# A change to a kernel

A Trainium2 kernel in raw Bass for eight cores. Each change is traced through the code before it is run; then its result is given, and at the end why.

## The reference

~~~python
import jax, jax.numpy as jnp
from jax import lax
import numpy as np
D_MODEL = 1024
BATCH = 8
SEQ = 2048
DEPTH = 2
DEC_BATCH = 128
DEC_SEQ = 4
PAST_LEN = 16384
PAGE_SIZE = 128
EXPAND = 2
D_MIX = EXPAND * D_MODEL
D_A = D_MIX // 2
D_B = D_MIX - D_A
N_HEADS_A = 8
HEAD_DIM_A = D_A // N_HEADS_A
N_HEADS_B = 8
CONV_A_W = 31
CONV_B_W = 3
D_IN = 3 * D_A + 4 * D_B
RMS_EPS = 1e-6
LN_EPS = 1e-5
kernel_name = "hybrid_conformer_shortconv_decode_step"
def rmsnorm(x, g):
    xf = x.astype(jnp.float32)
    xn = xf * lax.rsqrt(jnp.mean(xf * xf, axis=-1, keepdims=True) + RMS_EPS)
    return xn.astype(x.dtype) * g
def head_layernorm(x, g, b):
    bsz, t, c = x.shape
    xf = x.astype(jnp.float32).reshape(bsz, t, N_HEADS_A, HEAD_DIM_A)
    mu = jnp.mean(xf, axis=-1, keepdims=True)
    var = jnp.mean(jnp.square(xf - mu), axis=-1, keepdims=True)
    xn = ((xf - mu) * lax.rsqrt(var + LN_EPS)).reshape(bsz, t, c)
    return xn.astype(x.dtype) * g + b
def causal_dwconv(x, buf, w):
    width, c = w.shape
    xp = jnp.concatenate([buf.astype(x.dtype), x], axis=1)
    y = lax.conv_general_dilated(
        xp, w.reshape(width, 1, c).astype(x.dtype),
        window_strides=(1,), padding='VALID',
        dimension_numbers=('NWC', 'WIO', 'NWC'),
        feature_group_count=c)
    new_buf = xp[:, xp.shape[1] - (width - 1):, :]
    return y, new_buf
def hybrid_layer(x, buf_a, buf_b, norm_g, w_in, conv_a_w, conv_a_b, ln_a_g, ln_a_b, conv_b_w, w_out):
    h = rmsnorm(x, norm_g)
    p = jnp.einsum('btd,de->bte', h, w_in)
    splits = [D_A, 2 * D_A, 3 * D_A, 3 * D_A + D_B, 3 * D_A + 2 * D_B, 3 * D_A + 3 * D_B]
    a_val, a_gate, z_a, gb, gc, hb, z_b = jnp.split(p, splits, axis=-1)
    u = a_val * jax.nn.sigmoid(a_gate)
    ca, new_a = causal_dwconv(u, buf_a, conv_a_w)
    ca = head_layernorm(ca + conv_a_b, ln_a_g, ln_a_b)
    y_a = jax.nn.silu(ca) * jax.nn.silu(z_a)
    v = gc * hb
    cb, new_b = causal_dwconv(v, buf_b, conv_b_w)
    y_b = gb * cb * jax.nn.silu(z_b)
    y = jnp.einsum('bte,ed->btd', jnp.concatenate([y_a, y_b], axis=-1), w_out)
    return x + y, new_a, new_b
def trunk(x, bufs_a, bufs_b, norm_g, w_in, conv_a_w, conv_a_b, ln_a_g, ln_a_b, conv_b_w, w_out, final_g):
    new_as, new_bs = [], []
    for l in range(DEPTH):
        x, na, nb = hybrid_layer(x, bufs_a[l], bufs_b[l], norm_g[l], w_in[l], conv_a_w[l], conv_a_b[l],
                                 ln_a_g[l], ln_a_b[l], conv_b_w[l], w_out[l])
        new_as.append(na)
        new_bs.append(nb)
    return rmsnorm(x, final_g), jnp.stack(new_as, axis=0), jnp.stack(new_bs, axis=0)
def setup_inputs(seed: int = 0) -> dict:
    key = jax.random.key(seed)
    ks = jax.random.split(key, 14)
    f32 = jnp.float32
    x_prompt = jax.random.normal(ks[0], (BATCH, SEQ, D_MODEL), f32)
    x_sample = jax.random.normal(ks[1], (DEC_BATCH, DEC_SEQ, D_MODEL), f32)
    state_conv_a = 0.5 * jax.random.normal(ks[2], (DEPTH, DEC_BATCH, CONV_A_W - 1, D_A), f32)
    state_conv_b = 0.5 * jax.random.normal(ks[3], (DEPTH, DEC_BATCH, CONV_B_W - 1, D_B), f32)
    norm_g = 1.0 + 0.02 * jax.random.normal(ks[4], (DEPTH, D_MODEL), f32)
    w_in = jax.random.normal(ks[5], (DEPTH, D_MODEL, D_IN), f32) * D_MODEL ** -0.5
    conv_a_w = jax.random.normal(ks[6], (DEPTH, CONV_A_W, D_A), f32) * CONV_A_W ** -0.5
    conv_a_b = 0.01 * jax.random.normal(ks[7], (DEPTH, D_A), f32)
    ln_a_g = 1.0 + 0.02 * jax.random.normal(ks[8], (DEPTH, D_A), f32)
    ln_a_b = 0.01 * jax.random.normal(ks[9], (DEPTH, D_A), f32)
    conv_b_w = jax.random.normal(ks[10], (DEPTH, CONV_B_W, D_B), f32) * CONV_B_W ** -0.5
    w_out = jax.random.normal(ks[11], (DEPTH, D_MIX, D_MODEL), f32) * D_MIX ** -0.5
    final_g = 1.0 + 0.02 * jax.random.normal(ks[12], (D_MODEL,), f32)
    return {"x_prompt": x_prompt, "x_sample": x_sample,
            "state_conv_a": state_conv_a, "state_conv_b": state_conv_b,
            "norm_g": norm_g, "w_in": w_in, "conv_a_w": conv_a_w, "conv_a_b": conv_a_b,
            "ln_a_g": ln_a_g, "ln_a_b": ln_a_b, "conv_b_w": conv_b_w, "w_out": w_out,
            "final_g": final_g}
def reference(x_prompt, x_sample, state_conv_a, state_conv_b, norm_g, w_in, conv_a_w, conv_a_b,
              ln_a_g, ln_a_b, conv_b_w, w_out, final_g):
    bp = x_prompt.shape[0]
    zeros_a = jnp.zeros((DEPTH, bp, CONV_A_W - 1, D_A), x_prompt.dtype)
    zeros_b = jnp.zeros((DEPTH, bp, CONV_B_W - 1, D_B), x_prompt.dtype)
    y_prompt, new_conv_a_prompt, new_conv_b_prompt = trunk(
        x_prompt, zeros_a, zeros_b, norm_g, w_in, conv_a_w, conv_a_b, ln_a_g, ln_a_b, conv_b_w, w_out, final_g)
    y_sample, new_conv_a_sample, new_conv_b_sample = trunk(
        x_sample, state_conv_a, state_conv_b, norm_g, w_in, conv_a_w, conv_a_b, ln_a_g, ln_a_b, conv_b_w, w_out, final_g)
    return (y_prompt, y_sample, new_conv_a_prompt, new_conv_b_prompt, new_conv_a_sample, new_conv_b_sample)
~~~

## The kernel

This version passes the check below. Parts that the changes do not touch are left out, as marked.

~~~python
from contextlib import ExitStack
import numpy as np
import concourse.bass as bass
import concourse.mybir as mybir
from concourse.bass_utils import run_bass_kernel_spmd
F32 = mybir.dt.float32
BF16 = mybir.dt.bfloat16
AF = mybir.ActivationFunctionType
ALU = mybir.AluOpType
N_CORES = 8
D = 1024
DEPTH = 2
SEQ = 2048
NS = 16
DS = 4
NSD = NS * DS
T = SEQ + NSD
KC = 8
WA = 31
WB = 3
RMS_EPS = 1e-6
LN_EPS = 1e-5
BLOCKS = [(0, 424), (424, 424), (848, 424), (1272, 424), (1696, 416)]
NB = len(BLOCKS)
BW = 424
NPL = SEQ - BLOCKS[-1][0]
NW = 10
HP = 16
HQ = NPL // 2
QN = SEQ // 2
UQ = HP + QN
UHN = (WA - 1) * NS
USW = NS * (WA - 1 + DS)
NM = 4
NT = 8
RW = BW + 4 * (NM - 1)
NR = 2
NSQ = 4
VHN = (WB - 1) * NS
VSW = NS * (WB - 1 + DS)
A, B = "A", "B"
class Rot:
    def __init__(self, ids):
        self.ids = list(ids)
        self.i = 0
    def next(self):
        v = self.ids[self.i % len(self.ids)]
        self.i += 1
        return v
def weight_order():
    order, at = [], {}
# ... lines 52 to 66 left out
W_ORDER, W_AT = weight_order()
# ... lines 68 to 80 left out
W_USER = weight_user()
def plan():
# ... lines 83 to 85 left out
    def add(what, *key, at=None):
        out.append((what, key, at))
    def wload(n, gate=None):
        for _ in range(n):
            if w["loaded"] < len(W_ORDER) and w["loaded"] < w["dead"] + NW:
                add("wload", w["loaded"], at=gate)
                w["loaded"] += 1
    def wneed(i):
        wload(i - w["loaded"])
    def squares(n, b):
        for kp in range(4):
            add("sq", n, b, kp)
    def sums(n, b, bank):
        for kp in range(4):
            add("ss", n, b, kp, at=bank)
    def root(n, b):
        add("rr", n, b, at=rr.next())
    def stats(n, b, bank):
        squares(n, b)
        sums(n, b, bank)
        root(n, b)
    def apply(n, b, ks=range(KC)):
        for k in ks:
            add("ha", n, b, k)
    def final(b, ks, split=False):
        for k in ks:
            if split:
                add("fscale", b, k)
                add("fmul", b, k)
            else:
                add("fin", b, k)
            if k % 2:
                add("ystore", b, k // 2)
    def norm(n, b, ks):
        if n < DEPTH:
            apply(n, b, ks)
        else:
            final(b, ks)
    def conv(h, p, bk):
        for half in range(2):
            add("conv", h, p, half, at=bk[half])
        for half in range(2):
            add("cast", h, p, half, at=bk[half])
    bd = {}
    def mean(h, b, bank):
        add("mean", h, b, at=bank)
        add("d2", h, b, at=(bank, d2.next()))
        bd[h, b] = bank
    def var(h, b, bank):
        add("var", h, b, at=bank)
    def rstd(h, b, bank):
        add("rstd", h, b, at=(bank, 2 if b == NB - 1 else b % 2))
    tt_of = {}
    def norm_tt(h, b):
        tt_of[h, b] = tt.next()
        add("tt", h, b, at=(bd[h, b], tt_of[h, b]))
    def silu(h, b):
        add("silu", h, b, at=tt_of[h, b])
    def y(h, b):
        add("y", h, b, at=tt_of[h, b])
    th_of = {}
    def tanh(h, b, bank):
        th_of[h, b] = th.next()
        add("tanh", h, b, at=(bank, th_of[h, b]))
    def glu(h, b, bank):
        add("u", h, b, at=(bank, th_of[h, b]))
        add("copy", h, b)
# ... lines 153 to 217 left out
    def late_single(b, prev2):
        if b == 0 and prev2 is not None:
            norm_tt(prev2, 4)
            silu(prev2, 4)
    def out_block(o, b, next_bank, hook=None):
        for m in range(KC):
            bk = next_bank()
            add("out", o, b, m, at=bk)
            add("add", o, b, m, at=bk)
            if hook is not None:
                hook(m)
    def samples(h):
        j = h % 8
        w["dead"] += 3
        if j == 7:
            wload(1)
        add("samp", h, 0)
        wload(1 if j == 7 else 2)
        add("samp", h, 1)
        if j < 7:
            add("hista", h + 1)
    step_banks = ((2, 3, 1), (0, 2, 3), (1, 0, 2), (3, 1, 2), (0, 1, 0))
    def first_head():
        wneed(3)
        bk = [((0, 1, 2), (3, 4, 5))[b % 2] for b in range(NB - 1)]
        def gate(b):
            add("gate", 0, b, at=bk[b][0])
        def value_z(b):
            add("val", 0, b, at=bk[b][1])
            add("z", 0, b, at=bk[b][2])
        def evac(b):
            tanh(0, b, bk[b][0])
            glu(0, b, bk[b][1])
            add("sz", 0, b, at=bk[b][2])
        stats(0, 0, 6)
        add("cw_a", 0)
        add("cw_b")
        add("bias", at=7)
        add("cbias", at=7)
        apply(0, 0)
        gate(0)
        stats(0, 1, 7)
        apply(0, 1)
        value_z(0)
        stats(0, 2, 6)
        apply(0, 2)
        gate(1)
        value_z(1)
        evac(0)
        evac(1)
        add("cmat16")
        add("prep", 0)
        stats(0, 3, 7)
        apply(0, 3)
        gate(2)
        value_z(2)
        stats(0, 4, 6)
        evac(2)
        apply(0, 4, range(4))
        gate(3)
        value_z(3)
        add("hista", 0)
        evac(3)
        wload(1, gate=("u", 0, 3))
        sg, sv, sz = step_banks[4]
        conv(0, 0, (6, 7))
        apply(0, 4, range(4, 8))
        add("hist", 0)
        add("gate", 0, 4, at=sg)
        tanh(0, 4, sg)
        mean(0, 0, 6)
        add("val", 0, 4, at=sv)
        glu(0, 4, sv)
        mean(0, 1, 7)
        add("z", 0, 4, at=sz)
        add("sz", 0, 4, at=sz)
        var(0, 0, 4)
        var(0, 1, 5)
        rstd(0, 0, 4)
        rstd(0, 1, 5)
        add("prep", 1)
        samples(0)
    def a_step(h, b, cur, prev, prev2):
        l, j = divmod(h, 8)
        sg, sv, sz = step_banks[b]
        def extra(at):
            if h == 1 and b == 0:
                if at == 0:
                    norm_tt(0, 0)
                    norm_tt(0, 1)
                elif at == 1:
                    silu(0, 0)
                    silu(0, 1)
                elif at == 2:
                    y(0, 0)
                    y(0, 1)
            if h == 8:
                if b < 3 and at == 2:
                    apply(1, b + 2)
                if b == 0 and at == 1:
                    squares(1, 4)
                elif b == 0 and at == 3:
                    sums(1, 4, 6)
                    root(1, 4)
        pipe(0, b, cur, prev, prev2)
        extra(0)
        add("gate", h, b, at=sg)
        tanh(h, b, sg)
        pipe(1, b, cur, prev, prev2)
        late_single(b, prev2)
        extra(1)
        add("val", h, b, at=sv)
        glu(h, b, sv)
        pipe(2, b, cur, prev, prev2)
        extra(2)
        add("z", h, b, at=sz)
        add("sz", h, b, at=sz)
        pipe(3, b, cur, prev, prev2)
        extra(3)
        if b == NB - 1:
            samples(h)
        elif b == 2:
            wload((0, 2, 3, 3, 2, 3, 3, 3)[j], gate=("u", h, 2))
    pend = []
    def taps(h, b, acc):
        add("taps", h, b, at=acc)
    def flush():
        while pend:
            h, b = pend.pop(0)
            acc = ac.next()
            taps(h, b, acc)
            add("yb", h, b, at=acc)
# ... lines 350 to 376 left out
        add("cg", h, b, at=(bc, slot))
        if mid is not None:
            mid()
        if not first:
            bh = banks.next()
        add("bh", h, b, at=bh)
        if first:
            pipe(3, b, None, prev, prev - 1)
        add("v", h, b, at=(bh, slot))
        if not first:
            flush()
        pend.append((h, b))
        if last and not first:
            flush()
    add("consts")
    wload(1)
    wload(2, gate=("x", 0, 3))
    add("um")
    wload(2)
    b0_rot = ((2, 3, 6, 7, 0, 1), (0, 1, 4, 5, 6, 7, 2, 3), (0, 1, 4, 5, 2, 3), (2, 3, 4, 5, 0, 1), (0, 1, 4, 5, 6, 7, 2, 3))
    out_rot = ((0, 2, 3, 1), (1, 0, 2, 1, 0, 2, 3, 2), (3, 1, 0, 2), (0, 3, 2, 1), (2, 3, 1, 2, 3, 1, 0, 3))
    for l in range(DEPTH):
        for j in range(8):
            h = 8 * l + j
            if h == 0:
                first_head()
                continue
            prev = h - 1 if j else None
            prev2 = h - 2 if j > 1 else None
            wneed(W_AT[A, l, j] + (7 if j == 4 else 3))
            for b in range(NB):
                a_step(h, b, h, prev, prev2)
                if j == 4 and b >= 1:
                    out_block(4 * l, b - 1, Rot(out_rot[b]).next)
# ... lines 411 to 490 left out
PLAN = plan()
SIGNALS = {"taps": lambda h, b: 7 if b == NB - 1 else 3, "rr": lambda n, b: 2, "rstd": lambda h, b: 2,
           "samp": lambda h, half: 6,
           "u": lambda h, b: 4 if b == NB - 1 else 1, "v": lambda h, b: 4 if b == NB - 1 else 1}
def counts():
    table, total = {}, {}
    for what, key, _ in PLAN:
        total[what] = total.get(what, 0) + SIGNALS.get(what, lambda *k: 1)(*key)
        table[(what, *key)] = total[what]
    return table
COUNT = counts()
RR_SLOT = {key: at for what, key, at in PLAN if what == "rr"}
RR_BANK = {(key[0], key[1]): at for what, key, at in PLAN if what == "ss"}
D2_SLOT = {key: at[1] for what, key, at in PLAN if what == "d2"}
class Once:
    def __init__(self, engine):
        self.engine = engine
        self.seen = {}
    def wait_ge(self, sem, value):
        if self.seen.get(sem.num, 0) < value:
            self.engine.wait_ge(sem, value)
            self.seen[sem.num] = value
def build_nc():
    nc = bass.Bass("TRN2", target_bir_lowering=False)
    es = ExitStack()
    def din(name, shape, dt=F32):
        return nc.dram_tensor(name, list(shape), dt, kind="ExternalInput").ap()
    def dout(name, shape, dt=F32):
        return nc.dram_tensor(name, list(shape), dt, kind="ExternalOutput").ap()
# ... lines 520 to 536 left out
    def sb(name, shape, dt):
        return es.enter_context(nc.sbuf_tensor(name, list(shape), dt))
    x_sb = sb("x_sb", [128, KC, T], F32)
    h_sb = sb("h_sb", [128, KC, T], BF16)
    y_sb = sb("y_sb", [128, 4, T], BF16)
    ubuf = sb("ubuf", [128, 2, UQ], BF16)
    vsam = sb("vsam", [128, VSW], BF16)
    usam = sb("usam", [128, USW], BF16)
    rep = sb("rep", [128, NR, NT, RW], BF16)
    wsl = sb("wsl", [128, NW, 1024], BF16)
    wc = sb("wc", [128, 2, NM * NT, 32], BF16)
    um = sb("um_sb", [128, 4, 128], BF16)
    sq = sb("sq", [128, NSQ, 2, BW], BF16)
    d2 = sb("d2", [128, 2, BW], BF16)
    cb = sb("cb", [128, 2, BW], BF16)
    th_t = sb("th_t", [128, 2, BW], F32)
    sz_t = sb("sz_t", [128, 6, BW], F32)
    rstd_t = sb("rstd_t", [128, 3, BW], F32)
    tt_t = sb("tt_t", [128, 2, BW], F32)
    acc = sb("acc", [128, 2, BW], F32)
    prod = sq[:].rearrange("p a b n -> p (a b n)").bitcast(F32)[:, 0:32 * WA].rearrange("p (k n) -> p k n", k=WA)
    cbs = sb("cbs", [128, NSD], BF16)
    cmat16 = sb("cmat16", [128, 128], BF16)
    oa_t = sb("oa_t", [128, 8, WA - 1 + NSD], F32)
    ob_t = oa_t[:, :, 0:WB - 1 + NSD]
    hista = sb("hista", [128, 2, UHN + WA], F32)
    histb = sb("histb", [128, DEPTH, 8, (WB - 1) * NS], F32)
    cmat = sb("cmat_sb", [128, 160], F32)
    ones_s = sb("ones_s", [128, 128], BF16)
    ones_v = sb("ones_v", [128, 128], BF16)
    vecs = sb("vecs_sb", [128, 72], F32)
    cbias = sb("cbias", [128, 16], F32)
    cw_a = sb("cw_a_sb", [128, 8, 2 * NM * NT], F32)
    cw_b = sb("cw_b_sb", [128, DEPTH, 8, WB], F32)
    psum = es.enter_context(nc.psum_tensor("ps", [128, 8, 512], F32))
    stage_sem = {what: es.enter_context(nc.semaphore("s_" + what)) for what in dict.fromkeys(s[0] for s in PLAN)}
    def dma_sem(name):
        return es.enter_context(nc.semaphore("d_" + name))
    x_in = [[dma_sem(f"x{b}_{q}") for q in range(4)] for b in range(NB)]
    w_in = [dma_sem(f"w{i}") for i in range(NW)]
    hista_in = [dma_sem(f"hista{i}") for i in range(2)]
    rep_in = [dma_sem(f"rep{i}") for i in range(NR)]
    vecs_in, cmat_in, cwa_in, cwb_in, histb_in, um_in = [dma_sem(n) for n in ("vecs", "cmat", "cwa", "cwb", "histb", "um")]
    y_out = [dma_sem(f"y{q}") for q in range(4)]
    a_out, b_out, copy_out = dma_sem("a_out"), dma_sem("b_out"), dma_sem("copy_out")
    def done(what, *key, less=0):
        return stage_sem[what], COUNT[(what, *key)] - less
    def weight(i):
        return w_in[i % NW], 16 * (i // NW + 1)
    def copied(h, p):
        n = 3 * h + p
        return rep_in[n % NR], 128 * (n // NR + 1)
    def bank(i, n):
        return psum[:, i, 0:n]
    def sz_slot(h, b):
        return b if b < NB - 1 else NB - 1 + h % 2
    def cols(b):
        return BLOCKS[b]
    def bias_of(h):
        return cbias[:, h:h + 1]
    def finals(b):
        return [(f, b, k) for k in range(KC) for f in ("fin", "fmul") if (f, b, k) in COUNT]
    def tensor(e):
        pe = Once(e)
        emptied = {}
        def claim(bk):
            if bk in emptied:
                pe.wait_ge(*done(*emptied[bk]))
        def project(i, l, b, bk, what):
            c0, n = cols(b)
            slot = i % NW
            pe.wait_ge(*weight(i))
            claim(bk)
            for k in range(KC):
                pe.wait_ge(*done("ha", l, b, k))
                mm = e.matmul(bank(bk, n), lhsT=wsl[:, slot, k * 128:(k + 1) * 128], rhs=h_sb[:, k, c0:c0 + n],
                              start=(k == 0), stop=(k == KC - 1))
            mm.then_inc(stage_sem[what], 1)
        for what, key, at in PLAN:
            if what == "ss":
                n, b, kp = key
                nb = cols(b)[1]
                pe.wait_ge(*done("consts"))
                if kp == 0:
                    claim(at)
                pe.wait_ge(*done("sq", n, b, kp))
                for i in range(2):
                    mm = e.matmul(bank(at, nb), lhsT=ones_s[:], rhs=sq[:, kp, i, 0:nb],
                                  start=(kp == 0 and i == 0), stop=(kp == 3 and i == 1))
                mm.then_inc(stage_sem["ss"], 1)
                emptied[at] = ("rr", n, b)
            elif what == "bias":
                claim(at)
                pe.wait_ge(cmat_in, 16)
                pe.wait_ge(vecs_in, 16)
                e.matmul(psum[:, at, 0:16], lhsT=cmat[:, 0:128], rhs=vecs[:, 16:32], start=True, stop=True).then_inc(stage_sem["bias"], 1)
                emptied[at] = ("cbias",)
            elif what in ("gate", "val", "z"):
                h, b = key
                l, j = divmod(h, 8)
                project(W_AT[A, l, j] + ("gate", "val", "z").index(what), l, b, at, what)
# ... lines 638 to 643 left out
            elif what == "conv":
                h, p, half = key
                n = HQ if p == 2 else BW
                pe.wait_ge(*done("prep", h))
                pe.wait_ge(*copied(h, p))
                claim(at)
                for m in range(NM):
                    for q in range(4):
                        t, off = 4 * half + q, 4 * (NM - 1 - m)
                        mm = e.matmul(psum[32 * q:32 * q + 32, at, 0:n], lhsT=wc[:, h % 2, NM * t + m, :],
                                      rhs=rep[:, (3 * h + p) % NR, t, off:off + n],
                                      start=(m == 0), stop=(m == NM - 1), tile_position=(0, 32 * q), skip_group_check=True)
                mm.then_inc(stage_sem["conv"], 1)
                emptied[at] = ("cast", h, p, half)
            elif what == "mean":
                h, b = key
                p, single = b // 2, b == NB - 1
                n = HQ if single else BW
                pe.wait_ge(um_in, 16)
                pe.wait_ge(*done("cast", h, p, 0))
                pe.wait_ge(*done("cast", h, p, 1))
                for ph in ((0, 1) if single else (b % 2,)):
                    c = n * ph if single else 0
# ... lines 667 to 669 left out
                if single:
                    pe.wait_ge(*done("cmat16"))
                    pe.wait_ge(*done("samp", h, 1))
                    mm = e.matmul(psum[:, at, NPL:cols(b)[1]], lhsT=cmat16[:], rhs=cbs[:], start=False, stop=True, skip_group_check=True)
                mm.then_inc(stage_sem["mean"], 1)
                emptied[at] = ("tt", h, b)
            elif what == "var":
                h, b = key
                nb = cols(b)[1]
                claim(at)
                pe.wait_ge(*done("d2", h, b))
                e.matmul(bank(at, nb), lhsT=ones_v[:], rhs=d2[:, D2_SLOT[h, b], 0:nb], start=True, stop=True).then_inc(stage_sem["var"], 1)
                emptied[at] = ("rstd", h, b)
            elif what == "out":
# ... lines 684 to 687 left out
                claim(at)
                for kk in range(4):
                    pe.wait_ge(*weight(i0 + kk))
                    pe.wait_ge(*done("y" if part < 2 else "yb", 8 * l + 4 * (part % 2) + kk, b))
                for kk in range(4):
                    mm = e.matmul(bank(at, n), lhsT=wsl[:, (i0 + kk) % NW, m * 128:(m + 1) * 128], rhs=y_sb[:, kk, c0:c0 + n],
                                  start=(kk == 0), stop=(kk == 3))
                mm.then_inc(stage_sem["out"], 1)
                emptied[at] = ("add", o, b, m)
    def scalar(e):
        act = Once(e)
        root_free, th_free, sz_free, d2_free = {}, {}, {}, {}
        for what, key, at in PLAN:
            if what == "consts":
                e.dma_start(out=vecs[:], in_=vecs_d).then_inc(vecs_in, 16)
                e.dma_start(out=cmat[:], in_=cmat_d).then_inc(cmat_in, 16)
            elif what == "cw_a":
                l, = key
                if l:
                    act.wait_ge(*done("prep", 8 * l - 1))
                e.dma_start(out=cw_a[:], in_=cw_a_d[:, l]).then_inc(cwa_in, 16)
            elif what == "cw_b":
                e.dma_start(out=cw_b[:], in_=cw_b_d).then_inc(cwb_in, 16)
            elif what == "histb":
                e.dma_start(out=histb[:], in_=hist_b_d).then_inc(histb_in, 16)
            elif what == "oacopy":
                l, = key
                e.dma_start(out=oa_copy[l], in_=sa_orig[l, :, DS:WA - 1, :]).then_inc(copy_out, 16)
            elif what == "cbias":
                act.wait_ge(*done("bias"))
                e.activation(out=cbias[:], in_=psum[:, at, 0:16], func=AF.Copy).then_inc(stage_sem["cbias"], 1)
            elif what == "sq":
                n, b, kp = key
                c0, nb = cols(b)
                if n == 0:
                    act.wait_ge(x_in[b][kp], 16)
                else:
                    act.wait_ge(*done("add", 4 * n - 1, b, 2 * kp))
                    act.wait_ge(*done("add", 4 * n - 1, b, 2 * kp + 1))
                if b:
                    act.wait_ge(*done("ss", n, b - 1, kp))
                elif n:
                    act.wait_ge(*done("samp", 8 * n - 1, 1))
                e.activation(out=sq[:, kp, :, 0:nb], in_=x_sb[:, 2 * kp:2 * kp + 2, c0:c0 + nb], func=AF.Square).then_inc(stage_sem["sq"], 1)
            elif what == "rr":
                n, b = key
                nb = cols(b)[1]
                act.wait_ge(*done("ss", n, b, 3))
                for reader in root_free.get(at, ()):
                    act.wait_ge(*done(*reader))
                e.activation(out=rstd_t[:, at, 0:nb], in_=bank(RR_BANK[n, b], nb), func=AF.Ln, bias=RMS_EPS).then_inc(stage_sem["rr"], 1)
                act.wait_ge(*done("rr", n, b, less=1))
                e.activation(out=rstd_t[:, at, 0:nb], in_=rstd_t[:, at, 0:nb], func=AF.Exp, scale=-0.5).then_inc(stage_sem["rr"], 1)
                root_free[at] = [("ha", n, b, KC - 1)] if n < DEPTH else finals(b)
            elif what == "tanh":
                h, b = key
                bk, slot = at
                n = cols(b)[1]
                act.wait_ge(*done("gate", h, b))
                if slot in th_free:
                    act.wait_ge(*done(*th_free[slot]))
                e.activation(out=th_t[:, slot, 0:n], in_=bank(bk, n), func=AF.Tanh, scale=0.5).then_inc(stage_sem["tanh"], 1)
                th_free[slot] = ("u", h, b)
            elif what == "cg":
                h, b = key
                bk, slot = at
                n = cols(b)[1]
                act.wait_ge(*done("bc", h, b))
                act.wait_ge(*done(*th_free[slot]))
                e.activation(out=th_t[:, slot, 0:n], in_=bank(bk, n), func=AF.Copy).then_inc(stage_sem["cg"], 1)
                th_free[slot] = ("v", h, b)
            elif what in ("sz", "szb"):
                h, b = key
                n = cols(b)[1]
                slot = sz_slot(h, b)
                act.wait_ge(*done("z" if what == "sz" else "bz", h, b))
                if slot in sz_free:
                    act.wait_ge(*done(*sz_free[slot]))
                e.activation(out=sz_t[:, slot, 0:n], in_=bank(at, n), func=AF.Silu).then_inc(stage_sem[what], 1)
                sz_free[slot] = ("y" if what == "sz" else "yb", h, b)
            elif what == "d2":
                h, b = key
                bk, slot = at
                n = cols(b)[1]
                act.wait_ge(*done("mean", h, b))
                act.wait_ge(*done("cbias"))
                if slot in d2_free:
                    act.wait_ge(*done(*d2_free[slot]))
                e.activation(out=d2[:, slot, 0:n], in_=bank(bk, n), func=AF.Square, bias=bias_of(h)).then_inc(stage_sem["d2"], 1)
                d2_free[slot] = ("var", h, b)
            elif what == "rstd":
                h, b = key
                bk, slot = at
                n = cols(b)[1]
                act.wait_ge(*done("var", h, b))
                for reader in root_free.get(slot, ()):
                    act.wait_ge(*done(*reader))
                e.activation(out=rstd_t[:, slot, 0:n], in_=bank(bk, n), func=AF.Ln, bias=LN_EPS).then_inc(stage_sem["rstd"], 1)
                act.wait_ge(*done("rstd", h, b, less=1))
                e.activation(out=rstd_t[:, slot, 0:n], in_=rstd_t[:, slot, 0:n], func=AF.Exp, scale=-0.5).then_inc(stage_sem["rstd"], 1)
                root_free[slot] = [("tt", h, b)]
            elif what == "silu":
                h, b = key
                n = cols(b)[1]
                act.wait_ge(vecs_in, 16)
                act.wait_ge(*done("tt", h, b))
                e.activation(out=tt_t[:, at, 0:n], in_=tt_t[:, at, 0:n], func=AF.Silu,
                             scale=vecs[:, 32 + h:33 + h], bias=vecs[:, 48 + h:49 + h]).then_inc(stage_sem["silu"], 1)
            elif what == "fscale":
                b, k = key
                c0, n = cols(b)
                act.wait_ge(*done("sq", DEPTH, b, 3))
                e.activation(out=x_sb[:, k, c0:c0 + n], in_=x_sb[:, k, c0:c0 + n], func=AF.Copy,
                             scale=vecs[:, 64 + k:65 + k]).then_inc(stage_sem["fscale"], 1)
    def vector(e):
        dve = Once(e)
        tt_free, acc_free = {}, {}
        for what, key, at in PLAN:
            if what == "consts":
                e.memset(ones_s[:], 1.0 / D)
                e.memset(ones_v[:], 1.0 / 128)
                e.memset(ubuf[:, :, 0:HP], 0.0).then_inc(stage_sem["consts"], 1)
            elif what == "cmat16":
                dve.wait_ge(cmat_in, 16)
                e.tensor_scalar_mul(out=cmat16[:], in0=cmat[:, 0:128], scalar1=0.5).then_inc(stage_sem["cmat16"], 1)
            elif what == "ha":
                n, b, k = key
# ... lines 815 to 817 left out
                if n == 0:
                    dve.wait_ge(x_in[b][k // 2], 16)
                else:
                    dve.wait_ge(*done("add", 4 * n - 1, b, k))
                slot = RR_SLOT[n, b]
                e.scalar_tensor_tensor(out=h_sb[:, k, c0:c0 + nb], in0=x_sb[:, k, c0:c0 + nb], scalar=vecs[:, 8 * n + k:8 * n + k + 1],
                                       in1=rstd_t[:, slot, 0:nb], op0=ALU.mult, op1=ALU.mult).then_inc(stage_sem["ha"], 1)
            elif what == "fin":
                b, k = key
# ... lines 827 to 830 left out
                e.scalar_tensor_tensor(out=x_sb[:, k, c0:c0 + n], in0=x_sb[:, k, c0:c0 + n], scalar=vecs[:, 64 + k:65 + k],
                                       in1=rstd_t[:, slot, 0:n], op0=ALU.mult, op1=ALU.mult).then_inc(stage_sem["fin"], 1)
            elif what == "prep":
                h, = key
# ... lines 835 to 837 left out
                if h > 1:
                    dve.wait_ge(*done("conv", h - 2, 2, 1))
                e.tensor_tensor(
                    out=wc[:, h % 2, :, :].rearrange("r a (c p) -> r a c p", p=2),
                    in0=cmat[:, 128:160].rearrange("r (c p) -> r c p", p=2).unsqueeze(1).broadcast_to([128, NM * NT, 16, 2]),
                    in1=cw_a[:, j, :].rearrange("r (a p) -> r a p", p=2).unsqueeze(2).broadcast_to([128, NM * NT, 16, 2]),
                    op=ALU.mult).then_inc(stage_sem["prep"], 1)
            elif what == "hist":
                h, = key
                dve.wait_ge(hista_in[h % 2], 16 * (h // 2 + 1))
                if h:
                    dve.wait_ge(*done("samp", h - 1, 1))
                e.tensor_scalar_mul(out=usam[:, 0:UHN], in0=hista[:, h % 2, 0:UHN], scalar1=2.0).then_inc(stage_sem["hist"], 1)
            elif what == "u":
                h, b = key
# ... lines 853 to 855 left out
                q0 = HP + BW * (b // 2)
                dve.wait_ge(*done("tanh", h, b))
                dve.wait_ge(*done("val", h, b))
                if h:
                    for p in range(b // 2, min(b // 2 + 2, 3)):
                        dve.wait_ge(*copied(h - 1, p))
                if b < NB - 1:
                    e.scalar_tensor_tensor(out=ubuf[:, b % 2, q0:q0 + n], in0=th_t[:, slot, 0:n], scalar=1.0, in1=bank(bk, n),
                                           op0=ALU.add, op1=ALU.mult).then_inc(stage_sem["u"], 1)
                    continue
                hw = (WA - 1) // 2
                e.scalar_tensor_tensor(out=ubuf[:, :, q0:q0 + HQ], in0=th_t[:, slot, 0:NPL].rearrange("r (p q) -> r p q", p=2), scalar=1.0,
                                       in1=bank(bk, NPL).rearrange("r (p q) -> r p q", p=2),
                                       op0=ALU.add, op1=ALU.mult).then_inc(stage_sem["u"], 1)
                if h:
                    dve.wait_ge(*done("samp", h - 1, 1))
                e.scalar_tensor_tensor(out=usam[:, UHN:USW], in0=th_t[:, slot, NPL:n], scalar=1.0, in1=psum[:, bk, NPL:n],
                                       op0=ALU.add, op1=ALU.mult).then_inc(stage_sem["u"], 1)
                if l:
                    dve.wait_ge(b_out, 32 * l)
                e.scalar_tensor_tensor(out=oa_t[:, j, 0:hw], in0=th_t[:, slot, HQ - hw:HQ], scalar=1.0, in1=psum[:, bk, HQ - hw:HQ],
                                       op0=ALU.add, op1=ALU.mult).then_inc(stage_sem["u"], 1)
                e.scalar_tensor_tensor(out=oa_t[:, j, hw:], in0=th_t[:, slot, NPL - hw:n], scalar=1.0, in1=psum[:, bk, NPL - hw:n],
                                       op0=ALU.add, op1=ALU.mult).then_inc(stage_sem["u"], 1)
            elif what == "cast":
                h, p, half = key
                n = HQ if p == 2 else BW
                dve.wait_ge(*done("conv", h, p, half))
                if p:
                    dve.wait_ge(*done("mean", h, 2 * p - 1))
                elif h:
                    dve.wait_ge(*done("mean", h - 1, NB - 1))
                e.tensor_copy(cb[:, half, 0:n], bank(at, n)).then_inc(stage_sem["cast"], 1)
            elif what == "tt":
# ... lines 890 to 894 left out
                if slot in tt_free:
                    dve.wait_ge(*done(*tt_free[slot]))
                rs = 2 if b == NB - 1 else b % 2
                e.scalar_tensor_tensor(out=tt_t[:, slot, 0:n], in0=bank(bk, n), scalar=bias_of(h), in1=rstd_t[:, rs, 0:n],
                                       op0=ALU.add, op1=ALU.mult).then_inc(stage_sem["tt"], 1)
                tt_free[slot] = ("y", h, b)
            elif what == "y":
                h, b = key
                l, j = divmod(h, 8)
                c0, n = cols(b)
                dve.wait_ge(*done("silu", h, b))
                dve.wait_ge(*done("sz", h, b))
                o = 4 * l + j // 4
                if o:
                    dve.wait_ge(*done("out", o - 1, b, KC - 1))
                e.tensor_tensor(out=y_sb[:, j % 4, c0:c0 + n], in0=tt_t[:, at, 0:n], in1=sz_t[:, sz_slot(h, b), 0:n],
                                op=ALU.mult).then_inc(stage_sem["y"], 1)
            elif what == "add":
                o, b, m = key
                c0, n = cols(b)
                dve.wait_ge(*done("out", o, b, m))
                e.tensor_tensor(out=x_sb[:, m, c0:c0 + n], in0=x_sb[:, m, c0:c0 + n], in1=bank(at, n), op=ALU.add).then_inc(stage_sem["add"], 1)
            elif what == "astore":
                l, = key
                dve.wait_ge(*done("u", 8 * l + 7, NB - 1))
                e.tensor_scalar_mul(out=oa_t[:], in0=oa_t[:], scalar1=0.5).then_inc(stage_sem["astore"], 1)
            elif what == "bhist":
                h, = key
                dve.wait_ge(histb_in, 16)
                if h:
                    dve.wait_ge(*done("taps", h - 1, NB - 1))
                e.tensor_copy(vsam[:, 0:VHN], histb[:, h // 8, h % 8, :]).then_inc(stage_sem["bhist"], 1)
            elif what == "gbz":
# ... lines 928 to 931 left out
                dve.wait_ge(*done("szb", h, b))
                e.tensor_tensor(out=sz_t[:, slot, 0:n], in0=bank(at, n), in1=sz_t[:, slot, 0:n], op=ALU.mult).then_inc(stage_sem["gbz"], 1)
            elif what == "v":
                h, b = key
# ... lines 936 to 944 left out
                if b < NB - 1:
                    e.tensor_tensor(out=ubuf[:, b % 2, q0:q0 + n], in0=bank(bk, n), in1=th_t[:, slot, 0:n], op=ALU.mult).then_inc(stage_sem["v"], 1)
                    continue
                e.tensor_tensor(out=ubuf[:, :, q0:q0 + HQ], in0=bank(bk, NPL).rearrange("r (p q) -> r p q", p=2),
                                in1=th_t[:, slot, 0:NPL].rearrange("r (p q) -> r p q", p=2), op=ALU.mult).then_inc(stage_sem["v"], 1)
                e.tensor_tensor(out=vsam[:, VHN:], in0=psum[:, bk, NPL:n], in1=th_t[:, slot, NPL:n], op=ALU.mult).then_inc(stage_sem["v"], 1)
                dve.wait_ge(a_out, 32 * (l + 1))
                e.tensor_tensor(out=ob_t[:, j, 0:1], in0=psum[:, bk, HQ - 1:HQ], in1=th_t[:, slot, HQ - 1:HQ], op=ALU.mult).then_inc(stage_sem["v"], 1)
                e.tensor_tensor(out=ob_t[:, j, 1:], in0=psum[:, bk, NPL - 1:n], in1=th_t[:, slot, NPL - 1:n], op=ALU.mult).then_inc(stage_sem["v"], 1)
            elif what == "taps":
                h, b = key
# ... lines 956 to 959 left out
                def tap(out, v, k, step):
                    wcol = cw_b[:, l, j, k:k + 1]
                    if k == 0:
                        ins = e.tensor_scalar_mul(out=out, in0=v, scalar1=wcol)
                    else:
                        dve.wait_ge(*done("taps", h, b, less=SIGNALS["taps"](h, b) - step))
                        ins = e.scalar_tensor_tensor(out=out, in0=v, scalar=wcol, in1=out, op0=ALU.mult, op1=ALU.add)
                    ins.then_inc(stage_sem["taps"], 1)
# ... lines 968 to 990 left out
            elif what == "yb":
# ... lines 992 to 997 left out
                e.tensor_tensor(out=y_sb[:, j % 4, c0:c0 + n], in0=acc[:, at, 0:n], in1=sz_t[:, sz_slot(h, b), 0:n],
                                op=ALU.mult).then_inc(stage_sem["yb"], 1)
    def gpsimd(e):
        pool = Once(e)
        for what, key, at in PLAN:
            if what == "wload":
                i, = key
                where, l, c = W_ORDER[i]
                if at is not None and at[0] == "x":
                    pool.wait_ge(x_in[at[1]][at[2]], 16)
                elif at is not None:
                    pool.wait_ge(*done(*at))
                if i >= NW:
                    pool.wait_ge(*done(*W_USER[i - NW]))
                e.dma_start(out=wsl[:, i % NW, :], in_=(w_in_r if where == "in" else w_out_r)[l, c]).then_inc(w_in[i % NW], 16)
            elif what == "um":
                pool.wait_ge(x_in[NB - 1][3], 16)
                e.dma_start(out=um[:], in_=um_d).then_inc(um_in, 16)
            elif what == "samp":
                h, half = key
                t0 = 32 * half
                u = usam[:, t0:t0 + 32]
                if half == 0:
                    pool.wait_ge(hista_in[h % 2], 16 * (h // 2 + 1))
                    pool.wait_ge(*done("hist", h))
                    pool.wait_ge(*done("u", h, NB - 1, less=2))
                    if h % 8 == 0:
                        pool.wait_ge(*done("ss", h // 8, NB - 1, 3))
                if half or h:
                    pool.wait_ge(*done("samp", h - 1 + half, 1 - half))
                e.tensor_tensor(
                    out=prod[:, :, :], in0=bass.AP(u.tensor, u.offset, [list(u.ap[0]), [NS, WA], [1, 32]]),
                    in1=hista[:, h % 2, UHN:UHN + WA].unsqueeze(2).broadcast_to([128, WA, 32]), op=ALU.mult).then_inc(stage_sem["samp"], 1)
                n = WA
                step = 1
                while n > 2:
                    m = (n + 1) // 2
                    pool.wait_ge(*done("samp", h, half, less=6 - step))
                    e.tensor_tensor(out=prod[:, 0:n - m, :], in0=prod[:, 0:n - m, :], in1=prod[:, m:n, :], op=ALU.add).then_inc(stage_sem["samp"], 1)
                    n = m
                    step += 1
                pool.wait_ge(*done("samp", h, half, less=1))
                if h and half == 0:
                    pool.wait_ge(*done("mean", h - 1, NB - 1))
                e.tensor_tensor(out=cbs[:, t0:t0 + 32], in0=prod[:, 0, :], in1=prod[:, 1, :], op=ALU.add).then_inc(stage_sem["samp"], 1)
            elif what == "fmul":
                b, k = key
                c0, n = cols(b)
                pool.wait_ge(*done("fscale", b, k))
                pool.wait_ge(*done("rr", DEPTH, b))
                slot = RR_SLOT[DEPTH, b]
                e.tensor_tensor(out=x_sb[:, k, c0:c0 + n], in0=x_sb[:, k, c0:c0 + n], in1=rstd_t[:, slot, 0:n], op=ALU.mult).then_inc(stage_sem["fmul"], 1)
    def sync(e):
        sp = Once(e)
        for b, (c0, n) in enumerate(BLOCKS):
            for q in range(4):
                e.dma_start(out=x_sb[:, 2 * q:2 * q + 2, c0:c0 + n], in_=xT[:, 2 * q:2 * q + 2, c0:c0 + n]).then_inc(x_in[b][q], 16)
        for what, key, at in PLAN:
            if what == "copy":
# ... lines 1057 to 1062 left out
                if b % 2 == 0 and 3 * h + p >= NR:
                    hp, pp = divmod(3 * h + p - NR, 3)
                    sp.wait_ge(*done("conv", hp, pp, 1))
                for i in ((0, 1) if last else (b % 2,)):
                    for sh in range(4):
# ... lines 1068 to 1104 left out
_NC_CACHE = {}
def _get_nc():
    if "nc" not in _NC_CACHE:
        _NC_CACHE["nc"] = build_nc()
    return _NC_CACHE["nc"]
def _prep_shared(norm_g, w_in, conv_a_w, conv_a_b, ln_a_g, ln_a_b, conv_b_w, w_out, final_g):
# ... lines 1111 to 1124 left out
    um = np.zeros((4, 16, 2, 2, 2, 128), f)
# ... lines 1126 to 1129 left out
    um = um.reshape(128, 4, 128)
    cw_b = np.ascontiguousarray(np.asarray(conv_b_w, f).reshape(DEPTH, WB, 8, 128).transpose(3, 0, 2, 1))
    def pv(v):
        return np.asarray(v, f).reshape(-1, 8, 128).transpose(2, 0, 1).reshape(128, -1)
    vecs = np.ascontiguousarray(np.concatenate(
        [pv(norm_g), pv(conv_a_b), pv(ln_a_g), pv(ln_a_b), pv(np.asarray(final_g, f)[None])], axis=1))
    cmat = np.zeros((128, 160), f)
    cmat[:, 0:128] = np.eye(128, dtype=f) - f(1.0 / 128)
    cmat[:, 128:160] = 0.5 * np.tile(np.repeat(np.eye(16, dtype=f), 2, axis=1), (8, 1))
    return dict(w_in_r=w_in_r, w_out_r=w_out_r, cw_a=cw_a, cw_b=cw_b, vecs=vecs, cmat=cmat, um=um)
def _token_order():
    order = []
    for b in range(0, NB, 2):
        c0 = BLOCKS[b][0]
        c1 = c0 + 2 * BW if b + 1 < NB else SEQ
        order += list(range(c0, c1, 2)) + list(range(c0 + 1, c1, 2))
    return np.asarray(order + list(range(SEQ, T)))
# ... lines 1147 to 1195 left out
~~~

## The check

Each version is built for the chip and then run in the instruction-level simulator with its race detector on. The run must end, and the outputs must be finite and agree with the reference within bounds. A version can fail by a data race, a semaphore race, a deadlock, NaN or inf, wrong values, a read of memory that it has not written, or a refusal by the build. The simulator fills memory that was never written with NaN and refuses most reads of bytes that still belong to an earlier tile.

## Change 1, to the kernel above

~~~diff
--- before.py
+++ after.py
@@ -238,61 +238,74 @@
             add("hista", h + 1)
     step_banks = ((2, 3, 1), (0, 2, 3), (1, 0, 2), (3, 1, 2), (0, 1, 0))
     def first_head():
-        wneed(3)
-        bk = [((0, 1, 2), (3, 4, 5))[b % 2] for b in range(NB - 1)]
-        def gate(b):
-            add("gate", 0, b, at=bk[b][0])
-        def value_z(b):
-            add("val", 0, b, at=bk[b][1])
-            add("z", 0, b, at=bk[b][2])
         def evac(b):
-            tanh(0, b, bk[b][0])
-            glu(0, b, bk[b][1])
-            add("sz", 0, b, at=bk[b][2])
-        stats(0, 0, 6)
+            tanh(0, b, 4 * (b % 2))
+            glu(0, b, 1 + 4 * (b % 2))
+            add("sz", 0, b, at=2)
+            add("sz", 1, b, at=3)
+        def normalised(b):
+            if b:
+                for kp in range(2):
+                    add("sqp", b, kp)
+                for kp in range(2, 4):
+                    add("sq", 0, b, kp)
+            else:
+                squares(0, b)
+            sums(0, b, 6 + b % 2)
+            root(0, b)
+            apply(0, b)
+        def head(b):
+            add("gate", 0, b, at=4 * (b % 2))
+            add("val", 0, b, at=1 + 4 * (b % 2))
+            add("z", 0, b, at=2)
+        add("wload", 0, at=("x", 0, 0))
+        for i in (1, 2, 5):
+            add("wload", i, at=("x", 0, 3))
+        normalised(0)
+        add("cmat")
         add("cw_a", 0)
-        add("cw_b")
+        head(0)
+        normalised(1)
+        add("z", 1, 0, at=3)
+        evac(0)
+        head(1)
         add("bias", at=7)
         add("cbias", at=7)
-        apply(0, 0)
-        gate(0)
-        stats(0, 1, 7)
-        apply(0, 1)
-        value_z(0)
-        stats(0, 2, 6)
-        apply(0, 2)
-        gate(1)
-        value_z(1)
-        evac(0)
+        add("um")
+        normalised(2)
+        add("z", 1, 1, at=3)
         evac(1)
         add("cmat16")
         add("prep", 0)
-        stats(0, 3, 7)
-        apply(0, 3)
-        gate(2)
-        value_z(2)
-        stats(0, 4, 6)
+        head(2)
+        normalised(3)
+        add("z", 1, 2, at=3)
         evac(2)
-        apply(0, 4, range(4))
-        gate(3)
-        value_z(3)
+        for i in (3, 4):
+            add("wload", i, at=("x", 3, 3))
+        w["loaded"] = 6
+        head(3)
+        conv(0, 0, (0, 1))
         add("hista", 0)
+        add("hist", 0)
+        normalised(4)
+        mean(0, 0, 0)
+        add("z", 1, 3, at=3)
+        mean(0, 1, 1)
         evac(3)
+        add("cw_b")
         wload(1, gate=("u", 0, 3))
-        sg, sv, sz = step_banks[4]
-        conv(0, 0, (6, 7))
-        apply(0, 4, range(4, 8))
-        add("hist", 0)
+        sg, sv = 6, 7
         add("gate", 0, 4, at=sg)
         tanh(0, 4, sg)
-        mean(0, 0, 6)
         add("val", 0, 4, at=sv)
         glu(0, 4, sv)
-        mean(0, 1, 7)
-        add("z", 0, 4, at=sz)
-        add("sz", 0, 4, at=sz)
         var(0, 0, 4)
         var(0, 1, 5)
+        add("z", 0, 4, at=2)
+        add("sz", 0, 4, at=2)
+        add("z", 1, 4, at=3)
+        add("sz", 1, 4, at=3)
         rstd(0, 0, 4)
         rstd(0, 1, 5)
         add("prep", 1)
@@ -330,8 +343,9 @@
         glu(h, b, sv)
         pipe(2, b, cur, prev, prev2)
         extra(2)
-        add("z", h, b, at=sz)
-        add("sz", h, b, at=sz)
+        if h != 1:
+            add("z", h, b, at=sz)
+            add("sz", h, b, at=sz)
         pipe(3, b, cur, prev, prev2)
         extra(3)
         if b == NB - 1:
@@ -389,10 +403,6 @@
         if last and not first:
             flush()
     add("consts")
-    wload(1)
-    wload(2, gate=("x", 0, 3))
-    add("um")
-    wload(2)
     b0_rot = ((2, 3, 6, 7, 0, 1), (0, 1, 4, 5, 6, 7, 2, 3), (0, 1, 4, 5, 2, 3), (2, 3, 4, 5, 0, 1), (0, 1, 4, 5, 6, 7, 2, 3))
     out_rot = ((0, 2, 3, 1), (1, 0, 2, 1, 0, 2, 3, 2), (3, 1, 0, 2), (0, 3, 2, 1), (2, 3, 1, 2, 3, 1, 0, 3))
     for l in range(DEPTH):
@@ -554,6 +564,7 @@
     rstd_t = sb("rstd_t", [128, 3, BW], F32)
     tt_t = sb("tt_t", [128, 2, BW], F32)
     acc = sb("acc", [128, 2, BW], F32)
+    sz_first = y_sb[:, 2:4, :].rearrange("p a n -> p (a n)").bitcast(F32)
     prod = sq[:].rearrange("p a b n -> p (a b n)").bitcast(F32)[:, 0:32 * WA].rearrange("p (k n) -> p k n", k=WA)
     cbs = sb("cbs", [128, NSD], BF16)
     cmat16 = sb("cmat16", [128, 128], BF16)
@@ -590,6 +601,9 @@
         return psum[:, i, 0:n]
     def sz_slot(h, b):
         return b if b < NB - 1 else NB - 1 + h % 2
+    def sz_of(h, b):
+        c0, n = BLOCKS[b]
+        return sz_first[:, c0:c0 + n] if h == 1 else sz_t[:, sz_slot(h, b), 0:n]
     def cols(b):
         return BLOCKS[b]
     def bias_of(h):
@@ -619,7 +633,10 @@
                 pe.wait_ge(*done("consts"))
                 if kp == 0:
                     claim(at)
-                pe.wait_ge(*done("sq", n, b, kp))
+                if ("sq", n, b, kp) in COUNT:
+                    pe.wait_ge(*done("sq", n, b, kp))
+                else:
+                    pe.wait_ge(*done("sqp", b, kp))
                 for i in range(2):
                     mm = e.matmul(bank(at, nb), lhsT=ones_s[:], rhs=sq[:, kp, i, 0:nb],
                                   start=(kp == 0 and i == 0), stop=(kp == 3 and i == 1))
@@ -700,6 +717,9 @@
         for what, key, at in PLAN:
             if what == "consts":
                 e.dma_start(out=vecs[:], in_=vecs_d).then_inc(vecs_in, 16)
+                act.wait_ge(*done("consts"))
+                e.activation(out=th_t[:, 1, 0:1], in_=ones_s[:, 0:1], func=AF.Square)
+            elif what == "cmat":
                 e.dma_start(out=cmat[:], in_=cmat_d).then_inc(cmat_in, 16)
             elif what == "cw_a":
                 l, = key
@@ -759,8 +779,11 @@
             elif what in ("sz", "szb"):
                 h, b = key
                 n = cols(b)[1]
+                act.wait_ge(*done("z" if what == "sz" else "bz", h, b))
+                if what == "sz" and h == 1:
+                    e.activation(out=sz_of(h, b), in_=bank(at, n), func=AF.Silu).then_inc(stage_sem[what], 1)
+                    continue
                 slot = sz_slot(h, b)
-                act.wait_ge(*done("z" if what == "sz" else "bz", h, b))
                 if slot in sz_free:
                     act.wait_ge(*done(*sz_free[slot]))
                 e.activation(out=sz_t[:, slot, 0:n], in_=bank(at, n), func=AF.Silu).then_inc(stage_sem[what], 1)
@@ -907,7 +930,7 @@
                 o = 4 * l + j // 4
                 if o:
                     dve.wait_ge(*done("out", o - 1, b, KC - 1))
-                e.tensor_tensor(out=y_sb[:, j % 4, c0:c0 + n], in0=tt_t[:, at, 0:n], in1=sz_t[:, sz_slot(h, b), 0:n],
+                e.tensor_tensor(out=y_sb[:, j % 4, c0:c0 + n], in0=tt_t[:, at, 0:n], in1=sz_of(h, b),
                                 op=ALU.mult).then_inc(stage_sem["y"], 1)
             elif what == "add":
                 o, b, m = key
@@ -1011,8 +1034,15 @@
                     pool.wait_ge(*done(*W_USER[i - NW]))
                 e.dma_start(out=wsl[:, i % NW, :], in_=(w_in_r if where == "in" else w_out_r)[l, c]).then_inc(w_in[i % NW], 16)
             elif what == "um":
-                pool.wait_ge(x_in[NB - 1][3], 16)
+                pool.wait_ge(x_in[1][3], 16)
                 e.dma_start(out=um[:], in_=um_d).then_inc(um_in, 16)
+            elif what == "sqp":
+                b, kp = key
+                c0, n = cols(b)
+                xk = x_sb[:, 2 * kp:2 * kp + 2, c0:c0 + n]
+                pool.wait_ge(x_in[b][kp], 16)
+                pool.wait_ge(*done("ss", 0, b - 1, kp))
+                e.tensor_tensor(out=sq[:, kp, :, 0:n], in0=xk, in1=xk, op=ALU.mult).then_inc(stage_sem["sqp"], 1)
             elif what == "samp":
                 h, half = key
                 t0 = 32 * half
~~~

### Trace

1. The diff, hunk by hunk.
- `first_head`: new order. Head 1's z projections are brought forward (bank 3), the gate/val pairs use banks 0/1 and 4/5, z(0,b) uses bank 2, ss uses 6 + b%2, conv and mean of pair 0 use 0/1, and gate/val(0,4) use 6/7. Weights load in the order 0, 1, 2, 5, 3, 4, and `cmat`, `cw_a`, `cw_b`, `um` and `hist` move.
- `a_step`: z/sz are skipped for h = 1.
- The tail loses its early `wload`s and `um`.
- `sz_first` is an F32 view of `y_sb` rows 2 and 3; `sz_of` selects it for h = 1.
- PE ss waits on `sq` or `sqp`.
- ACT: a tiny Square into `th_t[:, 1, 0:1]`, a separate `cmat` load, and an sz branch for h = 1.
- DVE y reads `sz_of`.
- Pool: `um` waits on x_in[1][3]; new `sqp`.

2. Does the view fit? `y_sb[:, 2:4, :]` holds 2·2112 = 4224 bf16, which is 2112 F32 per partition. The last block is 1696..2112, exactly the end. The row start is 4224 elements in, so it is 4-byte aligned. sz(1,b) writes cols c0..c0+n and y(1,b) reads the same range after `done("sz", h, b)`. This closes.

3. Is a gate in `sz_first` overwritten before it is read? y(2,b) writes row 2, F32 cols c0/2..(c0+n)/2: b=0 covers 0..212, b=1 covers 212..424, b=4 covers 848..1056. These lie in blocks 0 to 2. y(3,0) covers 1056..1268 (block 2), y(3,3) covers 1692..1904 (blocks 3 and 4), and y(3,4) covers 1904..2112. Reads y(1,0..3) belong to head 2's passage. y(1,4) follows `late_single` in head 3, while y(3,·) comes in head 4. `pipe` is partly left out, so the exact y position is not visible, but tt(1,4) is printed at head 3 block 0 and the two tt slots wait on `tt_free` = y. A tt two uses later therefore waits for y(1,4). y(3,3) runs on the same strict-FIFO DVE (the Trainium skill's TensorE page calls ACT/DVE strict FIFO) after later tt and silu waits. y(0,b) and y(1,b) write rows 0 and 1, outside the view. This closes.

4. Are z and sz counts consistent? z(1,0..3) are added after normalised(1..4) and z(1,4) at the end; sz(1,0..3) are added in `evac`, and sz(1,4) at the end. The `if h != 1` removes the second set, so each key occurs once. Both PE and ACT walk PLAN order, so the cumulative counts match. Skipping `sz_free` for h = 1 leaves sz_t slots with y(0,b) as their last reader; sz(2,b) waits for that.

5. Do the PSUM banks deadlock or collide? What the gate/val/z branch records in `emptied` is in left-out lines 638–643; the readers tanh, u and sz are printed.
- Bank 2: z(0,1) needs sz(0,0), in evac(0) before head(1).
- Bank 3: z(1,1) needs sz(1,0), also in evac(0); z(1,3) needs sz(1,2).
- Banks 0/1: head(2) needs tanh/u(0,0). conv(0,0) needs tanh/u(0,2), from evac(2). mean(0,0) at 0 and mean(0,1) at 1 wait both casts.
- Banks 4/5: head(3) needs tanh/u(0,1). var needs tanh/u(0,3), from evac(3).
- Banks 6/7: ss(2) needs rr(0,0); bias at 7 needs rr(0,1); ss(3) needs cbias; ss(4) needs rr(0,2); gate(0,4) at 6 needs rr(0,4); val at 7 needs rr(0,3).
Every drain stands earlier in PLAN than the claim.

6. Does the handover to head 1 hold? Banks 0 and 1 now stay full until tt(0,0) and tt(0,1) in `extra(0)`. `step_banks[0]` is (2, 3, 1): gate(1,0) claims sz(0,4), val(1,0) claims sz(1,4), and the z on bank 1 is gone. gate(1,1) at bank 0 and gate(1,2) at bank 1 come after the tt entries. The open question is `pipe(0, 0, ...)`, before `extra(0)`: a conv on bank 0 or 1 with its cast ahead of tt on DVE would deadlock. The body is left out, but printed steps and `out_rot` occupy 0–3 during A steps, so its convs likely use 4–7. Not fully provable from printed lines; a small risk remains.

7. Is `sqp` ordered? Each waits x_in[b][kp] and ss(0,b-1,kp), the last reader of that sq slot. PE selects `done("sqp", b, kp)` where no sq key exists: b = 1..4, kp = 0, 1. ACT writes only kp 2 and 3 there. samp(0) reuses the bytes as `prod` after ss(0,4,3); sq(1,0) waits samp(7,1). Operands are SBUF on GPSIMD, and each Q7 core stays on its own partitions, so this is legal. x_sb is rewritten only by add, downstream of rr, ss and hence sqp.

8. Does Pool stall? Order: wload 0 (x 0,0), 1, 2, 5 (x 0,3), sqp(1), um, sqp(2), sqp(3), wload 3, 4 (x 3,3), sqp(4), wload 6 (u(0,3)), samp(0). z(1,0) needs weight 5, already queued. sqp(b) needs only ss(b-1), which precedes any use of weights 3 and 4. No cycle.

9. Do weight counts hold? `w["loaded"] = 6` matches 0..5 loaded. Weight 6 follows, then 7 and 8 in samples(0) with dead 3: total 9, one ahead of the former 8. The cap `dead + NW` remains, and later loads wait `W_USER`. If W_USER[5] is z(1,4), as the left-out `weight_user` should give, it now occurs sooner. Closes on the printed lines.

10. Is the warm-up Square safe? It waits `consts`, so ones_s is written. It writes th_t slot 1 without an increment; tanh(0,1) rewrites it. Between them ACT waits its own rr increment (`less=1`) from a later instruction of the same FIFO, so the write has finished. No reader sees it.

11. Constants and history. `cmat` loads on ACT after rr(0,0); bias and cmat16 wait cmat_in, and cmat16 precedes prep(0) on DVE. um is waited for by mean. cw_b's reader wait is in left-out lines, but its DMA still precedes every B block. hist(0) follows `hista` in PLAN and waits hista_in; SP's earlier copies need only u(0,0..2). It writes usam 0..480, u(0,4) the rest.

12. Does conv(0,0) run too early? It waits `copied(0, 0)`, blocks 0 and 1 only, and prep(0). copy(0,4) reuses rep slot 0 and needs conv(0,0,1), placed before glu(0,4). On DVE, cast(0,0) waits conv, whose inputs u(0,0) and u(0,1) are earlier. d2(0,0) and d2(0,1) on ACT precede tanh(0,3), and their means depend only on those casts and on um. Slots rr then rstd go through `root_free`. No cycle.

13. Weighing: no fault follows from a printed line. The riskiest new access is `sz_first` inside `y_sb`, closed by the order of y(1,4) before y(3,3) through `tt_free`. The residual doubt is the unseen bank use in `pipe`. The forecast is that the check will be passed.

Verdict before the run: it passes the check (chance of passing: 83 in 100).

### Result

The version passed the check.

## Why change 1 passed

A near version produced NaN or inf:

~~~text
NonfiniteError: dt.float32@ps_set+3072:[[4096, 128], [1, 416]]_acted has 26683 nan elements, 50.11080228365385%
~~~

From that version to this one:

~~~diff
--- before.py
+++ after.py
@@ -286,15 +286,15 @@
         w["loaded"] = 6
         head(3)
-        conv(0, 0, (6, 7))
+        conv(0, 0, (0, 1))
         add("hista", 0)
         add("hist", 0)
         normalised(4)
-        mean(0, 0, 6)
+        mean(0, 0, 0)
         add("z", 1, 3, at=3)
-        mean(0, 1, 7)
+        mean(0, 1, 1)
         evac(3)
         add("cw_b")
         wload(1, gate=("u", 0, 3))
-        sg, sv, sz = step_banks[4]
+        sg, sv = 6, 7
         add("gate", 0, 4, at=sg)
         tanh(0, 4, sg)
~~~

The weakest place is `mean`. Its printed lines wait for `um_in` and both casts, with no printed `claim(at)`, so a cast must prove the bank empty. That holds only if nothing takes the bank between a conv's cast and the mean. Here `conv(0, 0, (0, 1))` shares bank 0 with `mean(0, 0, 0)` and bank 1 with `mean(0, 1, 1)`; before the first mean `normalised(4)` uses bank 6, and between the two means `z(1,3)` uses bank 3. `sg, sv = 6, 7` then claims rr(0,4) and rr(0,3).

The near version had conv and mean on bank 6, with `sums(0, 4, 6)` in between. That ss claimed cast(0,0,0) and refilled the bank for rr(0,4). The mean then had nothing to hold it for rr: its cast waits were, or soon became, true.

The message fits. Offset 3072 is 6·512, bank 6; 416 is block 4's width, and in `first_head` only rr(0,4) applies a function to that view (rr(1,4) does so much later, in head 8). 26683 of 53248 is 50.11%: Ln of values near zero mean, half of them negative, as the mean output likely is. The rule is the code's: a matmul with `start` replaces the columns it writes, here in a bank whose last reader it does not await. On a chip (not run), the Trainium skill's PSUM page makes a TensorE write and a ScalarE read of one bank and quadrant at the same time a `PSUM_COLLISION` error.

The trace in hindsight. The forecast was right. Two remarks are too wide, without harm to the verdict. Step 3 says that "y(3,·) comes in head 4", but the printed `late_single` puts tt(3,4), and so y(3,4), in head 5, which is later still. Step 7 says that x_sb is "rewritten only by add", but `fin`, `fscale` and `fmul` also rewrite it, at the final norm. Step 5 came nearest: "mean(0,0) at 0 and mean(0,1) at 1 wait both casts" is correct, and the banks it lists let one see that nothing uses 0 or 1 in between. It did not say that the printed `mean` lacks `claim`, which is the real risk, and step 13 named `sz_first` instead. Step 6 rested on the unseen `pipe`, step 9 on `weight_user`, step 11 partly on the left-out SP and `prep` lines; step 3 inferred head 2's y order. The pass settles step 6's open doubt about a deadlock on banks 0 and 1 in the simulator.

To carry over. When a reordering moves other work between a producer and a consumer that share a PSUM bank, check that the consumer's wait covers the bank's latest reader, since a stage without a claim may wait only for an older one.
